# A change to a kernel

A Trainium2 kernel in raw Bass. Each change is traced through the code before it is run; then its result is given, and at the end why.

## The inputs

From the reference program:

~~~python
D_MODEL = 2048
BATCH = 1
SEQ = 256
DEPTH = 2
GRID_W = 64
CTX_LEN = 256
D_MLSTM = D_MODEL // 2
N_MLSTM_HEADS = 4
MLSTM_HEAD_DIM = D_MLSTM // N_MLSTM_HEADS
MLSTM_CHUNK = 64
QK_CONV = 3
N_DIR = 2
D_POOL = D_MODEL - D_MLSTM
POOL_WINDOWS = (2, 4, 8, 16)
N_POOL_GROUPS = len(POOL_WINDOWS)
POOL_GROUP_DIM = D_POOL // N_POOL_GROUPS
N_GATE = 2 * N_DIR * N_MLSTM_HEADS
N_IN_EVEN = 5 * D_MLSTM + N_GATE + 2 * D_POOL
EVEN_SPLITS = (D_MLSTM, 2 * D_MLSTM, 3 * D_MLSTM, 4 * D_MLSTM, 5 * D_MLSTM,
               5 * D_MLSTM + N_GATE, 5 * D_MLSTM + N_GATE + D_POOL)
D_SGU = D_MODEL
N_SGU_HEADS = 8
SGU_HEAD_DIM = D_SGU // N_SGU_HEADS
SGU_CHUNK = 128
N_IN_ODD = 3 * D_SGU
N_EVEN = (DEPTH + 1) // 2
N_ODD = DEPTH // 2
DEEPNORM_ALPHA = (2.0 * DEPTH) ** 0.25
DEEPNORM_BETA = (8.0 * DEPTH) ** -0.25
LN_EPS = 1e-5
DEPTH_2 = 1
PLE_DIM = 256
RMS_EPS = 1e-6
N_HEADS = 16
QK_NOPE_DIM = 128
QK_ROPE_DIM = 64
V_HEAD_DIM = 128
QK_HEAD_DIM = QK_NOPE_DIM + QK_ROPE_DIM
def setup_inputs(seed=0):
    out = dict(first_inputs(seed))
    for name, value in second_inputs(seed + 1).items():
        if name != "x":
            out[name + "_2"] = value
    return out
def setup_inputs(seed=0):
    import zlib
    import numpy as np
    out = dict(_drawn_inputs(seed))
    spreads = {}
    factors = {'ctx': 2.855,
     'conv_qk': 2.719,
     'b_igate': 64.0,
     'mh_norm_g': 5.963,
     'pool_scale': 4.221,
     'sgu_ln_g': 4.774,
     'sgu_ln_b': 7.933,
     'b_sp': 3.501,
     'b_gate_2': 8.0,
     'q_norm_2': 4.816,
     'kv_norm_2': 3.941,
     'b_rg_a_2': 64.0,
     'b_rg_x_2': 64.0,
     'ple_norm_2': 26.025,
     'conv_b_2': 5.63,
     'ffn_norm_2': 2.923}
    for name, (base, spread) in spreads.items():
        noise = np.random.default_rng([zlib.crc32(name.encode()), seed]).standard_normal(out[name].shape)
        drawn = base * np.exp(spread * noise) if base else spread * noise
        out[name] = __import__('jax').numpy.asarray(drawn.astype(out[name].dtype))
    for name, factor in factors.items():
        out[name] = (out[name] * factor).astype(out[name].dtype)
    return out
~~~

## The kernel

This version passes the check below. Parts that the changes do not touch are left out, as marked.

~~~python
from contextlib import ExitStack
import numpy as np
import concourse.bass as bass
from concourse import mybir
F32 = mybir.dt.float32
F32R = mybir.dt.float32r
U32 = mybir.dt.uint32
F16 = mybir.dt.float16
BF16 = mybir.dt.bfloat16
ALU = mybir.AluOpType
ACT = mybir.ActivationFunctionType
AX = mybir.AxisListType.X
# ... lines 13 to 32 left out
TG = 8
GR = 4
NG = KC // GR
BIG = 3.0e38
BARRED = -1.0e37
GATE_UP = 2.0 ** 15
# ... lines 39 to 95 left out
ADA = [("A", g, i, f) for g in range(NG) for i in range(8) for f in range(2)]
FIRST = (ADA[:30] + [("L", 0, 0, 0)] + ADA[30:37] + [("L", 0, 0, 1)] + ADA[37:45] + [("L", 1, 0, 0)]
         + ADA[45:52] + [("L", 1, 0, 1)] + ADA[52:] + [("L", g, 0, f) for g in (2, 3) for f in range(2)])
ROW_END = [[FIRST.index(("A", g, 4 * b + 3, 1)) for b in range(2)] for g in range(NG)]
# ... lines 100 to 142 left out
def program(nc, A, out):
    with ExitStack() as ctx:
# ... lines 145 to 158 left out
        mod = fixed("mod", [P, 96, 2], F32)
# ... lines 160 to 174 left out
        def S(name):
            if name not in sems:
                sems[name] = ctx.enter_context(nc.semaphore(name))
            return sems[name]
# ... lines 179 to 196 left out
        tc_ = zone("tmp_ctx", 66, [P, KC, T])
        tl_ = zone("tmp_lat", 82, [P, KC, T])
# ... lines 199 to 270 left out
        W = zone("peer_w", 32, [P, I2, T])
# ... lines 272 to 299 left out
        SPLITS = {
# ... lines 301 to 304 left out
            "pg": (xc, rt, "n2_hi", NG, "n2", 2)}
        block = ctx.enter_context(nc.Block())
        @block.sync
        def _(sp):
# ... lines 309 to 338 left out
            for g in range(NG):
                sp.wait_ge(S("final"), g + 1)
                sp.dma_start(out[:, g * GR:(g + 1) * GR, :], h[:, g * GR:(g + 1) * GR, :]).then_inc(S("out_done"), 16)
            sp.wait_ge(S("out_done"), 16 * NG)
# ... lines 343 to 355 left out
        def _(pool):
            def split_lo(name):
                if name in SPLITS:
                    pair, src, hi_name, before, done, n = SPLITS[name]
                    for g in range(n):
                        pool.wait_ge(S(hi_name), before + g + 1)
                        pool.tensor_tensor(flat(pair[1][:, g * GR:(g + 1) * GR, :]), flat(src[:, g * GR:(g + 1) * GR, :]),
# ... lines 363 to 395 left out
        def _(pe):
            def moving_ready(name, g):
# ... lines 398 to 401 left out
                else:
                    pe.wait_ge(S(done + "_dve"), sum(NG - e for e in earlier) + g - n + 1)
            def two_units(s, mv):
                for j, g in TURNS[s.name]:
# ... lines 406 to 420 left out
                    if j == 1 and g == NG - 1:
# ... lines 422 to 469 left out
            def v1_tokens():
                s = PLAN["v1"]
                pe.wait_ge(tile_free["D"], TILES + s.td)
                for j in range(s.npi):
                    n, block, g = s.n0 + j, j // NG, j % NG
# ... lines 475 to 495 left out
                    pe.wait_ge(tile_free["A"], TILES + s.ta)
# ... lines 497 to 517 left out
            def feature_sum(src, dst, ready, value, done):
                n = src.shape[1]
                for k in range(n):
                    if k % GR == 0 and (k == 0 or n == KC):
                        pe.wait_ge(S(ready), value + k // GR)
                    mm = pe.matmul(dst, ones, src[:, k, :], start=(k == 0), stop=(k == n - 1))
                mm.then_inc(S(done), 1)
            def ple_sums(a, b):
                pe.wait_ge(S("rms_t"), NG + b)
                for k in range(GR * a, GR * b):
                    if k % GR == 0:
                        pe.wait_ge(S("rms_in"), NG + 1 + k // GR)
                    mm = pe.matmul(bank[4][:, 0:T], ones, rq3[:, k, :], start=(k == 0), stop=(k == KC - 1),
                                   skip_group_check=True)
                if b == NG:
# ... lines 533 to 539 left out
            def ada_half(u, g, i, f):
                b = i // 4
                rows = bank[4 + b]
                if i % 4 == 0 and f == 0 and g:
                    pe.wait_ge(S("ada_rows"), 2 * (g - 1) + b + 1)
                for q in range(2):
                    k = 4 * (i % 4) + 2 * f + q
                    pe.matmul(rows[0:4, :], ch[:, k, :], hb[u][:, q * 512:(q + 1) * 512],
                              start=(k == 0), stop=False, skip_group_check=True)
                    mm = pe.matmul(rows[0:2, :], ch[:, k, 0:2], lb[u][:, q * 512:(q + 1) * 512],
                                   start=False, stop=(k == KC - 1), skip_group_check=True)
                mm.then_inc(half_done, 1)
            def ada_turn(g):
                pe.wait_ge(S("ada_rows"), 2 * g + 2)
                if g:
                    pe.wait_ge(S("mod_ready"), g)
# ... lines 556 to 571 left out
            for x, (kind, g, i, f) in enumerate(FIRST):
                u = x % NBUF
                for turned in range(NG - 1):
# ... lines 575 to 632 left out
            pe.wait_ge(S("mod_ready"), NG + 1)
# ... lines 634 to 641 left out
            pe.wait_ge(tile_free["A"], TILES + PLAN["poolw"].ta)
# ... lines 643 to 778 left out
            def att_transposes(hd):
# ... lines 780 to 782 left out
                for at_, src in ((P, 0), (T, P), (0, T)):
                    mm = pe.transpose(bank[2][:, at_:at_ + P], sm[hd % 2][:, src:src + P], ident)
# ... lines 785 to 838 left out
            pe.wait_ge(S("n1_ready"), NG)
# ... lines 840 to 863 left out
            pe.wait_ge(S("pu_ready"), NG)
# ... lines 865 to 869 left out
                pe.wait_ge(tile_free["A"], TILES + s.ta)
# ... lines 871 to 907 left out
                pe.wait_ge(tile_free["A"], TILES + s.ta - 1)
# ... lines 909 to 920 left out
                                    pe.wait_ge(tile_free["A"], TILES + s.ta)
# ... lines 922 to 932 left out
            pe.wait_ge(S("rms_t"), NG + 1)
            for j in range(2):
                for f in range(2):
                    b = (2 * (s.n0 + j) + f) % NBUF
                    pe.wait_ge(lo_done, 2 * (s.n0 + j) + f + 1)
                    if j == 0 and f == 1:
                        pe.wait_ge(S("rms_t"), NG + 2)
                    for t in range(4):
                        i = 8 * j + 4 * f + t
                        if j == 1 and i % 2 == 0:
                            pe.wait_ge(tile_free["A"], TILES + s.ta + i - 6)
                        for k in range(2):
                            for w, x in ((hb, 0), (hb, 1), (lb, 0)):
                                mm = pe.matmul(pp_tile(i),
                                               w[b][:, (2 * t + k) * P:(2 * t + k + 1) * P], pt_r[:, x, k, :],
                                               start=(k == 0 and w is hb and x == 0), stop=(k == 1 and w is lb),
                                               skip_group_check=True)
                    mm.then_inc(half_done, 1)
            pe.wait_ge(tile_free["A"], TILES + s.ta + 12)
            def pg_extra(it, j):
                if j == 0:
                    ple_sums(3, NG)
                    pe.wait_ge(tile_free["A"], TILES + PLAN["pg"].ta)
            run("pg", [xc], extra=pg_extra, early=True)
            acc_sum(bank[7][:, 0:T], 4, "rms_sum")
        @block.scalar
        def _(act):
            def hi(n, place, halves=(0, 1)):
                slot, loads, n_static = place
                act.wait_ge(slot_loaded[slot], 16 * loads)
                for f in halves:
                    b = (2 * n_static + f) % NBUF
                    act.wait_ge(half_done, 2 * n + f + 1)
                    act.activation(hb[b][:], ring[slot][:, f * HALF:(f + 1) * HALF], ACT.Copy).then_inc(hi_done, 1)
            def ahead(s, j, it, last):
                L = len(s.pattern)
                n = s.n0 + j + 1 + it * s.npi
                if j + 1 < s.npi:
                    u = s.u0 + s.npos[j + 1]
                    hi(n, (u % RING, u // RING + 1 + it * (L // RING), s.n0 + j + 1))
                elif not last:
                    u = s.u0 + s.npos[0]
                    hi(n, (u % RING, u // RING + 1 + (it + 1) * (L // RING), s.n0 + s.npi))
                else:
                    u = first_n_after(s)
                    if u is not None :
                        hi(n, (u % RING, u // RING + 1, s.n0 + s.npi * s.iters))
            def by_group(dst, src, func, ready, before, done):
                for g in range(NG):
                    act.wait_ge(S(ready), before + g + 1)
                    act.activation(flat(dst[:, g * GR:(g + 1) * GR, :]), flat(src[:, g * GR:(g + 1) * GR, :]), func
                                   ).then_inc(S(done), 1)
            roots = [0]
            def root(ap):
                roots[0] += 1
                act.preload_act_table(ACT.Sqrt)
                act.wait_ge(S("var_ready"), roots[0])
                act.activation(ap, ap, ACT.Sqrt).then_inc(S("root_done"), 1)
            def run(name, evac=None, first=(), mid=None, table=None, led=False):
                s = PLAN[name]
                def body(it, last):
                    for j in range(s.npi):
                        if j or not led:
                            ahead(s, j, it, last)
                        if j == 0 and table is not None and isinstance(it, int) and it == 0:
                            act.preload_act_table(table)
                        if evac is not None:
                            act.wait_ge(half_done, NBUF + 2 * (s.n0 + j + it * s.npi) + 2)
                            i = j + it * s.npi
                            evac(i, bank[(s.t0 + j) % TILES][:, 0:T]).then_inc(tile_free["A"], 1)
                        if first and isinstance(it, int) and it == 0 and j < len(first):
                            first[j]()
                iterations(act, s, body, mid, 1 if first or table is not None else 0)
            def at_chunk(t, i):
                if isinstance(i, int):
                    return t[:, i, :]
                return t[:, bass.ds(i, 1), :].rearrange("p a t -> p (a t)")
            act.wait_ge(S("cond_in"), 16)
            act.activation(flat(cond[:]), flat(cond[:]), ACT.Silu).then_inc(S("cond_ready"), 1)
            act.wait_ge(S("cond_ready"), 1)
            act.activation(ch[:, :, 0:2], cond[:], ACT.Copy).then_inc(S("cond_ready"), 1)
            act.wait_ge(S("init"), 1)
            s0 = PLAN["first"]
# ... lines 1016 to 1021 stand in the diff
                                   ).then_inc(S("xm_hi"), 1)
            for x in range(2 * NFIRST + 2):
                for g in range(NG):
                    for b in range(2):
                        if x == ROW_END[g][b] + 4:
                            act.wait_ge(half_done, NBUF + ROW_END[g][b] + 1)
                            ada_row(b)
                    if x == (ENDS[g] + 10 if g < 3 else 2 * NFIRST):
                        x_hi(g)
                u = s0.u0 + x // 2
                hi(x // 2, (u % RING, u // RING + 1, x // 2), (x % 2,))
# ... lines 1033 to 1042 stand in the diff
            run("v")
            act.wait_ge(S("gate_rows"), 2)
            act.activation(erow[:], erow[:], ACT.Exp, scale=-1.0).then_inc(S("rows_ready"), 1)
            def alpha_x():
                act.activation(flat(h[:]), flat(h[:]), ACT.Copy, scale=ALPHA).then_inc(S("ax0"), 1)
            run("k", first=(alpha_x,))
            run("q")
            act.wait_ge(tile_free["D"], TILES + PLAN["q"].td)
            act.activation(flat(kk[:]), flat(kk[:]), ACT.Silu).then_inc(S("qk_silu"), 1)
            act.wait_ge(tile_free["D"], TILES + PLAN["o"].td)
            act.activation(flat(qq[:]), flat(qq[:]), ACT.Silu).then_inc(S("qk_silu"), 1)
            act.preload_act_table(ACT.Sigmoid)
            s = PLAN["o"]
            for j in range(s.npi):
                ahead(s, j, 0, True)
                if j % 4 == 3:
                    act.wait_ge(half_done, NBUF + 2 * (s.n0 + j) + 2)
                    for t in range(2):
                        for q in range(2):
                            act.activation(sigo[:, t, j // 4 * 2 + q, :],
                                           bank[(s.t0 + 2 * (j // 4) + t) % TILES][:, q * T:(q + 1) * T], ACT.Sigmoid
                                           ).then_inc(tile_free["A"], 1)
            run("zm", lambda i, ps: act.activation(at_chunk(silm, i), ps, ACT.Silu), table=ACT.Silu)
            run("up")
            run("zp", lambda i, ps: act.activation(at_chunk(silp, i), ps, ACT.Silu), table=ACT.Silu)
            act.preload_act_table(ACT.Exp)
            act.wait_ge(S("pooled"), 1)
            for b in range(NH):
                act.wait_ge(S("bc_done"), b + 1)
                act.activation(flat(mb[:, 2 * b:2 * b + 2, :]), bank[4 + b][:], ACT.Copy).then_inc(S("bc_kept"), 1)
            act.wait_ge(S("bc_kept"), NH)
            act.wait_ge(S("scan_in"), 1)
            act.wait_ge(plain_done, PLAN["poolw"].p0 + 1)
            def weights(i):
                hd, d = i // 2, i % 2
                if i >= 2:
                    act.wait_ge(S("num_done"), i - 1)
                for t in range(4):
                    ins = act.activation(pt[i % 2][:, t, :], mb[:, i, :], ACT.Exp, scale=-1.0,
                                         bias=acol[:, d, t, hd:hd + 1])
                ins.then_inc(S("gexp"), 1)
            def forward_h(hd):
                act.wait_ge(S("den_f"), hd + 1)
                for c in range(2):
                    ins = act.activation(hk[:, hd, c, :], bank[c][:, 0:T], ACT.Copy, scale=dcol[:, 0, c:c + 1])
                ins.then_inc(S("h_half"), 1)
            def y_hi(g):
                act.wait_ge(S("y0"), g + 1)
                act.activation(flat(xl[0][:, g * GR:(g + 1) * GR, :]), flat(y0[:, g * GR:(g + 1) * GR, :]), ACT.Copy
                               ).then_inc(S("y0_hi"), 1)
            weights(0)
            weights(1)
            forward_h(0)
            y_hi(0)
            weights(2)
            weights(3)
            weights(4)
            forward_h(1)
            y_hi(1)
            weights(5)
            weights(6)
            forward_h(2)
            weights(7)
            root(hvar[:, 0:3, :])
            forward_h(3)
            root(hvar[:, 3:4, :])
            y_hi(2)
            y_hi(3)
            run("out0")
            act.dma_start(sgr[:], A["sgr"]).then_inc(S("sgr_in"), 16)
            ahead(PLAN["v1"], 0, 0, False)
            by_group(sq0, h, ACT.Square, "ln0_c", 0, "ln0_in")
            root(rstd[:])
            by_group(xl[0], tx, ACT.Copy, "xm1_tmp", 0, "xm1_hi")
            run("v1", led=True)
            run("u1", lambda i, ps: act.activation(at_chunk(uu, i), ps, ACT.Copy), first=(lambda: root(vrs[:]),))
            run("z1", lambda i, ps: act.activation(at_chunk(zz, i), ps, ACT.Silu), table=ACT.Silu)
            by_group(yh[0], uu, ACT.Copy, "y1", 0, "y1_hi")
            run("out1")
            ahead(PLAN["cc"], 0, 0, False)
# ... lines 1123 to 1146 left out
            act.activation(lam_s[:], lam_s[:], ACT.Exp, scale=-1.0).then_inc(S("lam_exp"), 1)
            def att_exp(hd):
                act.wait_ge(S("att_max"), hd + 1)
                for t, a, n in ((1, 0, T), (0, T, P)):
                    act.activation(sm[hd % 2][:, a:a + n], bank[(4, 7)[hd % 2]][:, a:a + n], ACT.Exp, scale=SCALE,
                                   bias=mx[:, 2 * (hd % 4) + t:2 * (hd % 4) + t + 1],
# ... lines 1153 to 1178 left out
            def rnn_sigmoids(c):
                act.wait_ge(S("rg_done"), c + 1)
                b = bank[5 + c % 2]
                act.activation(b[:, 0:T], b[:, 0:T], ACT.Sigmoid, bias=V("b_ra", c))
                act.activation(b[:, T:2 * T], b[:, T:2 * T], ACT.Sigmoid, bias=V("b_rx", c)).then_inc(S("rg_r"), 1)
# ... lines 1184 to 1203 left out
            for j in range(s.npi):
# ... lines 1205 to 1213 left out
                act.activation(ps, ps, ACT.Sigmoid, bias=V("b_gate", j)).then_inc(S("ga_gate"), 1)
# ... lines 1215 to 1218 left out
            def group_hi(dst, src, ready, done, g):
                act.wait_ge(S(ready), g + 1)
                act.activation(flat(dst[:, g * GR:(g + 1) * GR, :]), flat(src[:, g * GR:(g + 1) * GR, :]), ACT.Copy
# ... lines 1222 to 1225 left out
            run("gr", lambda i, ps: act.activation(at_chunk(xr, i), ps, ACT.Sigmoid, bias=gate_bias(16 + i)),
# ... lines 1227 to 1263 left out
                                       ACT.Gelu_apprx_tanh).then_inc(tile_free["A"], 1)
# ... lines 1265 to 1271 left out
                        act.activation(W[:, u, :], ps[:, 0:T], ACT.Gelu_apprx_tanh).then_inc(tile_free["A"], 1)
# ... lines 1273 to 1291 left out
                            act.wait_ge(tile_free["A"], TILES + s.ta)
# ... lines 1293 to 1296 left out
                act.wait_ge(tile_free["A"], TILES + s.ta - 1)
# ... lines 1298 to 1300 left out
            def rest_hi(g):
                act.wait_ge(S("rms_t"), NG + g + 1)
# ... lines 1303 to 1311 left out
                                   ).then_inc(tile_free["A"], 2)
# ... lines 1313 to 1342 left out
        def _(dve):
            seq_sem = S("dve_seq")
            seq = [0, 0]
            def go(ins):
                seq[0] += 1
                return ins.then_inc(seq_sem, 1)
# ... lines 1349 to 1418 left out
            def mcol(i, s):
                return mod[:, i, s:s + 1] if isinstance(i, int) else \
                    mod[:, bass.ds(i, 1), s:s + 1].rearrange("p a s -> p (a s)")
            def lo(pair, src, hi_name, value, done):
                dve.wait_ge(S(hi_name), value)
                dve.tensor_tensor(pair[1], src, pair[0].bitcast(F32), ALU.subtract).then_inc(S(done), 1)
            def lo_group(name, g):
                pair, src, hi_name, before, done, n = SPLITS[name]
                dve.wait_ge(S(hi_name), before + g + 1)
                dve.tensor_tensor(group(pair[1], g), group(src, g), group(pair[0], g).bitcast(F32), ALU.subtract
                                  ).then_inc(S(done + "_dve"), 1)
            def lo_rest(name):
                for g in range(SPLITS[name][5], NG):
                    lo_group(name, g)
            def unit_lo(name, j):
                s = PLAN[name]
                n = s.n0 + j
                if j - 1 not in LO_DVE[name]:
                    dve.wait_ge(lo_done, 2 * n)
                for f in range(2):
                    b = (2 * n + f) % NBUF
                    dve.wait_ge(hi_done, 2 * n + f + 1)
                    dve.tensor_tensor(lb[b][:], ring[(s.u0 + s.npos[j]) % RING][:, f * HALF:(f + 1) * HALF],
                                      hb[b][:].bitcast(F32), ALU.subtract).then_inc(lo_done, 1)
            def log1p(z, w, w2, acc):
                go(dve.tensor_scalar(w, z, 2.0, None, ALU.add)); sync()
                go(dve.reciprocal(w, w)); sync()
                go(dve.tensor_tensor(w, w, z, ALU.mult)); sync()
                go(dve.tensor_tensor(w2, w, w, ALU.mult)); sync()
                go(dve.tensor_scalar(acc, w2, 1.0 / 15, None, ALU.mult)); sync()
                for k in range(6, 0, -1):
                    go(dve.scalar_tensor_tensor(acc, acc, 1.0 / (2 * k + 1), w2, ALU.add, ALU.mult)); sync()
                go(dve.scalar_tensor_tensor(acc, acc, 1.0, w, ALU.add, ALU.mult)); sync()
                go(dve.tensor_scalar(acc, acc, 2.0, None, ALU.mult)); sync()
            def inv_sqrt(dst, total, n, eps):
                go(dve.tensor_scalar(dst, total, 1.0 / n, eps, ALU.mult, ALU.add))
                event("var_ready")
                dve.wait_ge(S("root_done"), events["var_ready"])
                go(dve.reciprocal(dst, dst)); sync()
            def group(t, g):
                return t[:, g * GR:(g + 1) * GR, :]
            def layer_norm(x, total, sum_sem, centred, each, name, meanwhile, behind):
                dve.wait_ge(S(sum_sem), 1)
                for g in range(NG):
                    dve.scalar_tensor_tensor(group(x, g), bc(total[0][:, 0:T], GR), -1.0 / D, group(x, g),
                                             ALU.mult, ALU.add).then_inc(S(centred), 1)
                dve.wait_ge(S(centred), NG)
                meanwhile()
                dve.wait_ge(S(sum_sem), 2)
                inv_sqrt(rstd[:], total[1][:, 0:T], D, LN_EPS)
                for g in range(NG):
                    go(dve.tensor_tensor(group(x, g), group(x, g), bc(rstd[:], GR), ALU.mult))
                    if g:
                        lo_group(behind, g - 1)
                    sync()
                    for c in range(g * GR, (g + 1) * GR):
                        each(c)
                    event(name)
                lo_group(behind, NG - 1)
            def acc_start():
                go(dve.memset(hacc[:], 0.0)); sync()
            def add_acc(x, s, i):
                dve.wait_ge(tile_free["D"], TILES + s.td + i)
                return dve.tensor_tensor(hacc[:], hacc[:], x, ALU.add)
            def add_square(x, s, i):
                sync()
                dve.wait_ge(tile_free["D"], TILES + s.td + i)
                go(dve.tensor_tensor(hsq[:], x, x, ALU.mult)); sync()
                return dve.tensor_tensor(hacc[:], hacc[:], hsq[:], ALU.add)
            def acc_done(s):
                dve.wait_ge(tile_free["D"], TILES + s.td + s.npi * s.iters * s.tiles)
                event("h_acc")
            def event(name):
                sync()
                dve.memset(tick[:], 0.0).then_inc(S(name), 1)
                dve.wait_ge(S(name), events.setdefault(name, 0) + 1)
                events[name] += 1
            events = {}
            for i, (sem_, n) in enumerate(((half_done, NBUF), (tile_free["D"], TILES), (tile_free["A"], TILES),
                                           (S("v_tok"), 1), (S("g_done"), 2), (S("g_used"), 2),
                                           (S("init"), 1))):
                dve.memset(rstd[:, i:i + 1], 0.0).then_inc(sem_, n)
            dve.wait_ge(S("cond_ready"), 2)
            dve.tensor_tensor(ch[:, :, 2:4], cond[:], ch[:, :, 0:2].bitcast(F32), ALU.subtract).then_inc(S("cond_lo"), 1)
            def modulated(g):
                dve.wait_ge(S("ada_cols"), g + 1)
                if g == 0:
                    dve.wait_ge(S("vec_in"), 16)
                for b, first, one in ((0, 16, 1.0), (1, 0, 0.0)):
                    cols = bank[6][:, 16 * b:16 * b + 16].rearrange("p (c s) -> p c s", s=4)
                    part = mod[:, first + GR * g:first + GR * (g + 1), :]
                    bias = V("ada_b", first + GR * g, GR).unsqueeze(2).to_broadcast([P, GR, 2])
# ... lines 1511 to 1522 stand in the diff
            for x in range(2 * NFIRST + 1):
                for g in range(NG):
                    if x == (ENDS[g] + 6 if g < 3 else 2 * NFIRST):
                        modulated(g)
                    if x == (ENDS[g] + 11 if g < 3 else 2 * NFIRST):
                        x_lo(g)
                if x < 2 * NFIRST:
                    b = x % NBUF
                    dve.wait_ge(hi_done, x + 1)
                    dve.tensor_tensor(lb[b][:], ring[x // 2 % RING][:, x % 2 * HALF:(x % 2 + 1) * HALF],
                                      hb[b][:].bitcast(F32), ALU.subtract).then_inc(lo_done, 1)
            dve.wait_ge(half_done, NBUF + 2 * NFIRST)
            dve.wait_ge(S("xm_lead"), 2 * NG)
            for t in range(4):
                for m in range(2):
                    dve.tensor_copy(vst[:, t, m, :], bank[t][:, m * T:(m + 1) * T]).then_inc(S("v_lead"), 1)
            ada_start(0)
            s = PLAN["gates"]
            dve.wait_ge(half_done, NBUF + 2 * s.n0 + 2)
            for m in range(2):
                a = T - m * T
                ps = bank[7][:, m * T:(m + 1) * T]
                go(dve.tensor_scalar(gi[:, a:a + T], ps[0:64, 0:T], vec[0:64, VOFF["gate_b"]:VOFF["gate_b"] + 1], None,
                                     ALU.add))
                dve.tensor_copy(gf[:, a:a + T], ps[64:128, 0:T]).then_inc(tile_free["D"], 1)
            dve.wait_ge(tile_free["D"], TILES + 2)
            go(dve.tensor_scalar(gf[:], gf[:], vec[0:64, VOFF["gate_b"] + 1:VOFF["gate_b"] + 2], None, ALU.add)); sync()
            go(dve.scalar_tensor_tensor(gt[:], gf[:], -1.0, gf[:], ALU.mult, ALU.max))
            event("gate_abs")
            s = sv = PLAN["v"]
            def v_out(i):
                dve.wait_ge(S("vt_done"), i + 1)
                dve.tensor_copy(vv[:, :, i // 2, (i % 2) * P:(i % 2 + 1) * P], bank[6][:].rearrange("p (t f) -> p t f", t=4)
                                ).then_inc(S("v_tok"), 1)
            def v_step(j):
                if j >= 1:
                    ada(sv, j, 0)
                dve.wait_ge(half_done, NBUF + 2 * (sv.n0 + j) + 2)
                for m in range(2):
                    dve.tensor_copy(vst[:, j, m, :], bank[(sv.t0 + 2 * j + m) % TILES][:, 0:T]
                                    ).then_inc(tile_free["D"], 1)
                v_out(j + 1)
                if j < 1:
                    ada(sv, j, 0)
            v_out(0)
            dve.wait_ge(S("gate_exp"), 1)
            log1p(gw[:], gt[:], gp[:], gq[:])
            v_step(0)
            go(dve.tensor_scalar(gf[:], gf[:], 0.0, None, ALU.min)); sync()
            go(dve.tensor_tensor(gf[:], gf[:], gq[:], ALU.subtract))
            go(dve.memset(gp[:], 0.0)); sync()
            def scan(dst, src, other, op, init):
                go(dve.tensor_tensor_scan(dst[0:4, :], src[0:4, :], other[0:4, :], init, op, op))
                go(dve.tensor_tensor_scan(dst[32:36, T - 1::-1], src[32:36, T - 1::-1], other[32:36, T - 1::-1],
                                          init, op, op)); sync()
                go(dve.tensor_tensor_scan(dst[32:36, 2 * T - 1:T - 1:-1], src[32:36, 2 * T - 1:T - 1:-1],
                                          other[32:36, 2 * T - 1:T - 1:-1], dst[32:36, 0:1], op, op)); sync()
            scan(gt, gf, gp, ALU.add, 0.0)
            go(dve.tensor_tensor(gi[:], gi[:], gt[:], ALU.subtract))
            event("gate_rows")
            v_step(1)
            scan(gw, gi, gi, ALU.max, 0.0)
            go(dve.tensor_copy(mrow[:], gw[:, T:2 * T]))
            go(dve.tensor_tensor(erow[:], gw[:, T:2 * T], gt[:, T:2 * T], ALU.add))
            sync()
            go(dve.tensor_scalar(erow[:], erow[:], -88.0, None, ALU.max))
            event("gate_rows")
            for j in range(2, 4):
                v_step(j)
            def conv3(name, dst, i, ps, a):
                go(dve.tensor_scalar(at(dst, i, a, a + T), ps, vcol(name, 8 + i), None, ALU.mult)); sync()
                go(dve.scalar_tensor_tensor(at(dst, i, a + 1, a + T), ps[:, 0:T - 1], vcol(name, i),
                                            at(dst, i, a + 1, a + T), ALU.mult, ALU.add)); sync()
                return dve.scalar_tensor_tensor(at(dst, i, a, a + T - 1), ps[:, 1:T], vcol(name, 16 + i),
                                                at(dst, i, a, a + T - 1), ALU.mult, ALU.add)
            dve.wait_ge(S("gate_cols"), 1)
            go(dve.tensor_copy(acol[:].rearrange("p d t h -> p (d t h)"), bank[5][:, 0:32]))
            event("scan_in")
            s = PLAN["k"]
            def k_body(it):
# ... lines 1603 to 1625 left out
            go(dve.tensor_tensor(mod[:, 32:48, 0], bank[4][:, 96:112], V("ada_b", 32, KC), ALU.add))
            go(dve.tensor_tensor(mod[:, 48:64, 0], bank[4][:, 80:96], V("ada_b", 48, KC), ALU.add))
            go(dve.scalar_tensor_tensor(mod[:, 64:80, 0], bank[4][:, 64:80], 1.0, V("ada_b", 64, KC), ALU.add, ALU.add))
            dve.wait_ge(S("gate_cols"), 2)
            go(dve.tensor_copy(ecol[:].rearrange("p d t h -> p (d t h)"), bank[5][:, 32:48]))
            event("mod_ready")
# ... lines 1632 to 1646 left out
            dve.wait_ge(tile_free["A"], TILES + PLAN["poolw"].ta)
# ... lines 1648 to 1747 left out
            def residual(name, col):
                s = PLAN[name]
                acc_start()
                def evac(i, ps, _):
                    go(dve.scalar_tensor_tensor(at(h, i), ps, mcol(col + i, 0), at(h, i), ALU.mult, ALU.add)); sync()
# ... lines 1753 to 1758 left out
            go(dve.tensor_tensor(mod[:, 64:80, 0], bank[4][:, 112:128], mod[:, 64:80, 0], ALU.add)); sync()
            go(dve.tensor_tensor(mod[:, 64:80, 1], mod[:, 64:80, 0], V("pln_g", 0, KC), ALU.mult))
            go(dve.tensor_tensor(mod[:, 48:64, 1], mod[:, 64:80, 0], V("pln_b", 0, KC), ALU.mult)); sync()
            go(dve.tensor_tensor(mod[:, 48:64, 1], mod[:, 48:64, 1], mod[:, 48:64, 0], ALU.add)); sync()
            def body(c):
                go(dve.tensor_scalar(tx[:, c, :], h[:, c, :], mcol(64 + c, 1), mcol(48 + c, 1), ALU.mult, ALU.add))
# ... lines 1765 to 1769 left out
            go(dve.tensor_scalar(mod[:, 64:80, 0], V("pln_g", 0, KC), ALPHA, None, ALU.mult))
            go(dve.tensor_scalar(mod[:, 48:64, 0], V("pln_b", 0, KC), ALPHA, None, ALU.mult)); sync()
            def scaled_h(c):
                go(dve.tensor_scalar(h[:, c, :], h[:, c, :], mcol(64 + c, 0), mcol(48 + c, 0), ALU.mult, ALU.add))
            s = PLAN["v1"]
            for j in range(s.npi):
# ... lines 1776 to 1779 left out
                if j % NG == NG - 1:
                    block = j // NG
# ... lines 1782 to 1806 left out
            dve.wait_ge(tile_free["A"], TILES + PLAN["z1"].ta)
# ... lines 1808 to 1821 left out
            for g in range(NG):
# ... lines 1823 to 1826 left out
                dve.wait_ge(tile_free["A"], TILES + PLAN["z1"].ta + GR * (g + 1))
# ... lines 1828 to 1831 left out
            go(dve.tensor_tensor(mod[:, 80:96, 0], bank[4][:, 144:160], V("ada_b", 80, KC), ALU.add)); sync()
            residual("out1", 80)
            def cc_vectors():
                go(dve.tensor_tensor(mod[:, 64:80, 0], V("pln_g", 16, KC), V("attn_n", 0, KC), ALU.mult))
                go(dve.tensor_tensor(mod[:, 48:64, 0], V("pln_b", 16, KC), V("attn_n", 0, KC), ALU.mult))
            def body(c):
                go(dve.tensor_scalar(rt[:, c, :], h[:, c, :], mcol(64 + c, 0), mcol(48 + c, 0), ALU.mult, ALU.add))
# ... lines 1839 to 1846 left out
            def add_squares(g):
                dve.wait_ge(S("rms_in"), g + 1)
                go(dve.tensor_tensor(group(rq, 0), group(rq, 0), group(rq, g), ALU.add)); sync()
                if g == NG - 1:
# ... lines 1851 to 1988 left out
            def conv4(i, ps, _):
                x = at(xcv, i)
                go(dve.tensor_scalar(x, ps, vcol("conv_w", 48 + i), vcol("conv_b", i), ALU.mult, ALU.add)); sync()
                for j in (2, 1, 0):
                    ins = dve.scalar_tensor_tensor(at(xcv, i, 3 - j, T), ps[:, 0:T - 3 + j], vcol("conv_w", 16 * j + i),
                                                   at(xcv, i, 3 - j, T), ALU.mult, ALU.add)
                    if j:
                        go(ins); sync()
                return ins
# ... lines 1998 to 2037 left out
            dve.wait_ge(tile_free["A"], TILES + PLAN["gr"].ta)
            for g in range(NG):
# ... lines 2040 to 2042 left out
            dve.wait_ge(tile_free["A"], TILES + PLAN["ro"].ta)
# ... lines 2044 to 2046 left out
            def split_lo(name, g):
                pair, src, hi_name, before, done, _ = SPLITS[name]
                lo([group(pair[0], g), group(pair[1], g)], group(src, g), hi_name, before + g + 1, done + "_dve")
# ... lines 2050 to 2103 left out
            def top16(rows, vals, idx, split=()):
                for r in range(2):
                    for k, (x, v, _) in enumerate(zip(rows, vals, idx)):
# ... lines 2107 to 2110 left out
                    for k, (x, v, i) in enumerate(zip(rows, vals, idx)):
# ... lines 2112 to 2115 left out
                    if r == 0:
                        for k, (x, v, _) in enumerate(zip(rows, vals, idx)):
# ... lines 2118 to 2185 left out
            for r in range(2):
# ... lines 2187 to 2202 left out
                def gated(i, rows, r=r):
# ... lines 2204 to 2206 left out
                    w_ = W[:, 0:rows, i * TG:(i + 1) * TG]
                    ins = dve.scalar_tensor_tensor(w_, ps[:, 0:rows, :], 1.0 / GATE_UP, w_, ALU.mult, ALU.mult)
                    if rows < I2:
                        ins = dve.tensor_scalar(W[:, rows:I2, i * TG:(i + 1) * TG], ps[:, rows:I2, :], 1.0 / GATE_UP,
                                                None, ALU.mult)
                    ins.then_inc(S("g_used"), 1)
                def u_gate(u, built, n, r=r, s=s):
                    if built == 0:
                        dve.wait_ge(tile_free["A"], TILES + s.ta + u + 1)
# ... lines 2216 to 2220 left out
                                      ).then_inc(tile_free["A"], 1)
# ... lines 2222 to 2245 left out
                dve.wait_ge(tile_free["A"], TILES + PLAN[f"peer_v{r}"].ta)
# ... lines 2247 to 2270 left out
            dve.wait_ge(tile_free["A"], TILES + PLAN["pp"].ta + PLAN["pp"].npi * PLAN["pp"].tiles)
# ... lines 2272 to 2315 left out
def layout(a):
# ... lines 2317 to 2347 left out
    rows = {"v": ada[4, 0:4], "k": ada[3], "q": ada[2, 0:4], "o": ada[2, 4:8], "zm": ada[2, 8:12], "up": ada[2, 12:16]}
    ow = we[:, cols["o"]:cols["o"] + m].reshape(4, 4, P, 2, 512).transpose(3, 0, 2, 1, 4).reshape(8, P, UNIT)
    put("o", ow, rows["o"])
    for name in ("v", "k", "q", "zm", "up", "zp"):
        put(name, units(we[:, cols[name] + (512 if name == "v" else 0):cols[name] + m]), rows.get(name))
# ... lines 2353 to 2358 left out
    vw = wo[:, D:2 * D].reshape(NG, GR, P, 4, 512).transpose(3, 0, 2, 1, 4).reshape(16, P, UNIT)
# ... lines 2360 to 2407 left out
    return {"w": w, "rgw": rgw, "sgr": sgr, "vec": vecs, "con": con, "con2": con2, "cond": cond, "xT": feature_major(a["x"][0]),
            "ctxT": feature_major(a["ctx"][0]), "pT": feature_major(a["p_2"][0, 0])}
# ... lines 2410 to 2421 left out
~~~

## The check

Each version is built for the chip and then run in the instruction-level simulator with its race detector on. The run must end, and the outputs must be finite and agree with the reference within bounds. A version can fail by a data race, a semaphore race, a deadlock, NaN or inf, wrong values, a read of memory that it has not written, or a refusal by the build. The simulator fills memory that was never written with NaN and refuses most reads of bytes that still belong to an earlier tile.

## Change 1, to the kernel above

~~~diff
--- before.py
+++ after.py
@@ -1016,6 +1016,14 @@
             def ada_row(b):
                 act.activation(arow[:, b, :], bank[4 + b][0:4, :], ACT.Copy).then_inc(S("ada_rows"), 1)
             def x_hi(g):
+                act.wait_ge(S("mod_ready"), g + 1)
+                act.wait_ge(S("x_in"), 16 * (g + 1))
+                act.wait_ge(S("ctx_in"), 16 * (g + 1))
+                for src, s, tmp in ((h, 0, tl_), (tc_, 1, tc_)):
+                    for c in range(GR * g, GR * (g + 1)):
+                        ins = act.activation(tmp[:, c, :], src[:, c, :], ACT.Identity, bias=mod[:, c, s:s + 1],
+                                             scale=mod[:, 16 + c, s:s + 1])
+                    ins.then_inc(S("xm_tmp"), 1)
                 for m, (pair, src) in enumerate(((xl, tl_), (xc, tc_))):
                     act.wait_ge(S("xm_tmp"), 2 * g + m + 1)
                     act.activation(flat(pair[0][:, g * GR:(g + 1) * GR, :]), flat(src[:, g * GR:(g + 1) * GR, :]), ACT.Copy
@@ -1033,10 +1041,11 @@
                 if x == 4:
                     act.dma_start(con[:], A["con"]).then_inc(S("con_in"), 16)
                     act.dma_start(vec[:], A["vec"]).then_inc(S("vec_in"), 16)
-                if x == 8:
-                    act.dma_start(h[:], A["xT"]).then_inc(S("x_in"), 16)
-                if x == 12:
-                    act.dma_start(tc_[:], A["ctxT"]).then_inc(S("ctx_in"), 16)
+                for g in range(NG):
+                    if x == (8, 20, 36, 52)[g]:
+                        rows = slice(GR * g, GR * (g + 1))
+                        act.dma_start(h[:, rows, :], A["xT"][:, rows, :]).then_inc(S("x_in"), 16)
+                        act.dma_start(tc_[:, rows, :], A["ctxT"][:, rows, :]).then_inc(S("ctx_in"), 16)
             run("gates")
             act.wait_ge(S("gate_abs"), 1)
             act.activation(gw[:], gt[:], ACT.Exp, scale=-1.0).then_inc(S("gate_exp"), 1)
@@ -1511,12 +1520,6 @@
                     go(dve.scalar_tensor_tensor(part, cols[:, :, 0:2], one, bias, ALU.add, ALU.add)); sync()
                     go(dve.tensor_tensor(part, cols[:, :, 2:4], part, ALU.add))
                 event("mod_ready")
-                for x, s, tmp, name in ((h, 0, tl_, "x_in"), (tc_, 1, tc_, "ctx_in")):
-                    if g == 0:
-                        dve.wait_ge(S(name), 16)
-                    for c in range(GR * g, GR * (g + 1)):
-                        go(dve.tensor_scalar(tmp[:, c, :], x[:, c, :], mcol(16 + c, s), mcol(c, s), ALU.mult, ALU.add))
-                    event("xm_tmp")
             def x_lo(g):
                 for m, (pair, src) in enumerate(((xl, tl_), (xc, tc_))):
                     lo([group(pair[0], g), group(pair[1], g)], group(src, g), "xm_hi", 2 * g + m + 1, "xm_lead")
~~~

### Trace

1. Hunks, in order.
 - Hunk 1, ScalarE `x_hi(g)`: adds waits on `mod_ready`, `x_in` and `ctx_in`. It then adds eight Identity activations, `h` to `tl_` and `tc_` to `tc_`, with `mod` columns as bias and scale and one `xm_tmp` increment per source.
 - Hunk 2, the ScalarE first loop: the whole-tensor loads at x = 8 and x = 12 become four row-group pairs at x = 8, 20, 36, 52. Each adds 16 to `x_in` or `ctx_in`.
 - Hunk 3, VectorE `modulated(g)`: removes the `x_in` and `ctx_in` waits, the `tensor_scalar` modulation and the `xm_tmp` events.

2. Positions. `ADA` has 4*8*2 = 64 entries and `FIRST` adds 8 L entries, so it has 72. The x loop of ScalarE runs over range(2 * NFIRST + 2), and `x // 2` indexes units. With two halves per unit, 72 entries make NFIRST = 36. The last half of row group g is ADA index 16g + 15.
 - g = 0: ADA 15, FIRST 15.
 - g = 1: ADA 31, one L before it, FIRST 32.
 - g = 2: ADA 47, three L before it, FIRST 50.
 - g = 3: ADA 63, four L before it, FIRST 67.

 The second entry of `ROW_END[g]` therefore holds 15, 32, 50, 67. The definition of `ENDS` is left out. If it names the same positions, the calls `x_hi(g)` fall at x = 25, 42, 60, 72. Whatever `ENDS` holds, `x_hi(0)` cannot sensibly precede `ada_row(1)` for group 0, at x = 15 + 4 = 19, because it needs `mod_ready` from those rows.

3. Operands of the new activation. `tmp[:, c, :]` and `src[:, c, :]` are [P, T]. `mod[:, c, s:s + 1]` and `mod[:, 16 + c, s:s + 1]` are [P, 1] F32. ScalarE computes func(scale * in + bias) with per-partition pointer operands. The removed operation was in * mod[16 + c] + mod[c], so the roles match: scale takes 16 + c and bias takes c. For g = 3, c runs 12..15 and 16 + c runs 28..31, inside 96. Values agree.

4. Who writes `mod` before the read? `modulated(g)` writes first = 16 and first = 0, each for GR columns from GR * g, then calls `event("mod_ready")`. `event` runs `sync()` before its increment. `act.wait_ge(S("mod_ready"), g + 1)` covers columns 4g..4g+3 and 16+4g..19+4g. All these increments come from VectorE events, each of which waits for its own count before the next. No mixed increments can meet this wait.

5. `xm_tmp` inside ScalarE. For group 0, the fourth `h` activation raises it to 1 and the fourth `tc_` activation to 2. The following waits are 2 * g + m + 1 = 1 and 2. For g = 3 the counts are 7 and 8, waited as 7 and 8. Only the last of four activations increments. The Trainium skill's "PSUM — Partial Sum Buffer" page calls the ScalarE queue strict FIFO and says engine-attached updates fire on completion, so the last one's completion covers the earlier three. In the in-place `tc_` case, each activation has the same input and output pattern at equal addresses. This closes.

6. Removed block on VectorE. `x_lo` reads `tl_` and `tc_` after `lo(..., "xm_hi", 2 * g + m + 1, ...)`. The `xm_hi` increment comes from a ScalarE copy that itself waited on `xm_tmp`. The read stays ordered behind the new writer.

7. Does moving the work create a cycle? ScalarE at x = 25 waits for `mod_ready` 1. VectorE reaches `modulated(0)` at x = 15 + 6 = 21, needing `hi_done` only through 21, which ScalarE issued before x = 25. Previously ScalarE waited for `xm_tmp` 1, raised after that same `mod_ready` event, so the dependence is not new. At x = 72 VectorE has needed `hi_done` up to 72, from x = 0..71. The loads for group 3 were issued at x = 52. No cycle appears.

8. Do the four loads cover their readers? `rows` is 0:4, 4:8, 8:12, 12:16, and `x_hi(g)` reads exactly chunks 4g..4g+3. By intent, count 16 * (g + 1) stands for groups 0..g. The question is whether that count can mean anything else.

9. Trace `x_in`. ScalarE issues group 0 at x = 8 and group 1 at x = 20. Between them stand calls to `hi`, which wait on `slot_loaded` and `half_done`, and `ada_row` waits on `half_done`. None waits on `x_in` or `ctx_in`, and no other printed producer depends on those loads before then. At x = 25, `act.wait_ge(S("x_in"), 16)` runs with both DMAs possibly in flight, and 32 increments can reach the semaphore. Eight from group 0 plus eight from group 1 meet the wait while half of group 0 has not landed.

10. Could queue order rescue it? Both DMAs leave from ScalarE. The Trainium skill's "DMA: Bandwidth & Descriptors" page says completion is not FIFO per issuing engine, that each participating engine posts its own +1, and that two DMAs in flight on one semaphore let a wait pass before the earlier one has landed. It asks for one semaphore per in-flight slot. Elapsed time between x = 8 and x = 25 is no ordering. The suspicion stands.

11. Middle and last trips. At x = 42 the wait is for 32, with group 2 issued at x = 36: up to 48 increments are outstanding or done. At x = 60 the wait is for 48, with group 3 issued at x = 52. At x = 72 the wait for 64 equals the total, so it alone is exact. `ctx_in` repeats the pattern. Before the change each semaphore received one 16 and was waited at 16, which was exact. The `out_done` use on SyncE also shares a semaphore, but it waits only for the full 16 * NG.

12. Does this depend on the assumed `ENDS`? The group 1 issue would have to follow the group 0 wait to be safe. `x_hi` stands at the top of the trip and the issue at its bottom. The last of the group 0 rows are copied by `ada_row(1)` at x = 19, and ScalarE must then receive `mod_ready`. VectorE's `modulated(0)` runs at ENDS[0] + 6 and `x_hi(0)` at ENDS[0] + 10. With ENDS[0] = 15 the issue at 20 precedes the wait at 25 by five trips.

13. Weighing. Arithmetic, counts on `xm_tmp`, `mod` visibility and deadlock all close. The partial-count waits on `x_in` and `ctx_in` do not: in program structure, on every schedule, the later DMA is unordered with the earlier wait. In a run the bytes probably land in time, so values would look right, but a race detector judges ordering. The first such wait is `x_in` >= 16 at `x_hi(0)`. The forecast is a semaphore race. The unordered data read of `h` is its consequence and ranks second.

Verdict before the run: it fails with a semaphore race (chance of passing: 12 in 100).

### Result

The version failed with a semaphore race.

~~~text
SemaphoreRace: Activation (I-22807) waits for semaphore $200 x_in >= 16, which can be met by Activation (I-22749) (incremented it to 16) and also by Activation (I-22791) (incremented it to 32): on hardware the wait may pass after either.
~~~

## Trying a fix

Steps 9 to 11 found this fault: at `x_hi(0)` the wait I-22807 for `x_in` >= 16 is open to group 0's load I-22749 and group 1's load I-22791. Holding each later pair until the earlier counts are full orders its increments, for `ctx_in` too.

~~~diff
--- before.py
+++ after.py
@@ -1044,4 +1044,7 @@
                 for g in range(NG):
                     if x == (8, 20, 36, 52)[g]:
+                        if g:
+                            act.wait_ge(S("x_in"), 16 * g)
+                            act.wait_ge(S("ctx_in"), 16 * g)
                         rows = slice(GR * g, GR * (g + 1))
                         act.dma_start(h[:, rows, :], A["xT"][:, rows, :]).then_inc(S("x_in"), 16)
~~~

Before group g is issued, ScalarE sees 16 * g on both semaphores, so every increment a later `x_hi` wait does not count comes after those it does. At x = 20, 36 and 52 the waited loads are already issued and wait on nothing later, so no cycle appears. No semaphore or space is added. The remaining risk is a second fault behind the first, likely in left-out users of `h`, `tc_` or `mod`; a pass is expected. Chance of passing: 85 in 100.

The patched version passed the check.

It was not run on a chip. The patch cures the fault but adds more order than the data need: a later pair's `dma_start` calls now wait until all earlier loads of `h` and `tc_` have landed, so loads of successive groups no longer overlap, and ScalarE may be held at x = 20, 36 and 52. The wait on `ctx_in` was not tested alone. The run met no second fault, in the left-out lines that use `h`, `tc_` or `mod` either.

## Why change 1 failed

The deciding rule is that a wait for a count races with an increment it did not count but which can also meet it in place of a counted one, unless that increment comes after the wait or after the counted ones. That a partial count does not show which bytes landed comes from the Trainium skill's "DMA: Bandwidth & Descriptors" page. Before the change, one load per semaphore protected these lines.

On a chip, the activations could read rows of `h` or `tc_` that had not arrived.

The trace in hindsight. The forecast of the trace was right. Step 9 decided it, with step 10 supplying the completion rule and step 12 the issue order.

Steps 2, 7, 9, 11 and 12 rested on a guess at the unprinted `ENDS`. For group 0 the message settles only the order that matters; it does not give the value of `ENDS[0]`. The waits in groups 1 and 2, and those on `ctx_in`, are not separately reported. Step 12 is too strict where it says that the group 1 issue would have to follow the group 0 wait. The patched version leaves that issue at x = 20 and the wait in `x_hi(0)` where it was, and passes, because the issue now follows the increments which that wait counts.

To carry over. When one DMA load is split into several that share a semaphore, check for each wait below the total whether a later load can be issued before the counted ones have landed. If so, count each group on its own semaphore and wait for that group's full total, or hold each later load until the earlier counts are full, or, where all the loads are issued before the wait, wait for the total of all the loads.
